# A change to a kernel

A Trainium2 kernel in Tile. Each change is traced through the code before it is run; then its result is given, and at the end why.

## The inputs

From the reference program:

~~~python
D_MODEL = 1024
BATCH = 1
SEQ = 2048
DEPTH = 1
CHUNK = 64
QBLK = 128
MIX_WIDTH = D_MODEL
DIFF_QK_DIM = 64
DIFF_V_DIM = 2 * DIFF_QK_DIM
DIFF_HEADS = (MIX_WIDTH // 2) // DIFF_V_DIM
SB_DIM = 64
SB_HEADS = (MIX_WIDTH // 2) // SB_DIM
NUM_BUCKETS = 32
MAX_DISTANCE = 128
D_FF = ((8 * D_MODEL + 3 * 256 - 1) // (3 * 256)) * 256
EPS = 1e-6
DIFF_Q_COLS = DIFF_HEADS * 2 * DIFF_QK_DIM
DIFF_V_COLS = DIFF_HEADS * DIFF_V_DIM
SB_COLS = SB_HEADS * SB_DIM
IN_COLS = 2 * DIFF_Q_COLS + DIFF_V_COLS + 3 * SB_COLS
SPLIT_POINTS = (DIFF_Q_COLS, 2 * DIFF_Q_COLS, 2 * DIFF_Q_COLS + DIFF_V_COLS,
                2 * DIFF_Q_COLS + DIFF_V_COLS + SB_COLS,
                2 * DIFF_Q_COLS + DIFF_V_COLS + 2 * SB_COLS)
kernel_name = "hymba_diffattn_stickbreaking_block"
_drawn_inputs = setup_inputs
def setup_inputs(seed: int = 0) -> dict:
    key = jax.random.key(seed)
    ks = jax.random.split(key, 20)
    f32 = jnp.float32
    def gain(k, shape):
        return 1.0 + 0.05 * jax.random.normal(k, shape, f32)
    return {
        "x": jax.random.normal(ks[0], (BATCH, SEQ, D_MODEL), f32),
        "norm1_w": gain(ks[1], (DEPTH, D_MODEL)),
        "w_in": jax.random.normal(ks[2], (DEPTH, D_MODEL, IN_COLS), f32) * D_MODEL ** -0.5,
        "q_norm_w": gain(ks[3], (DEPTH, DIFF_QK_DIM)),
        "k_norm_w": gain(ks[4], (DEPTH, DIFF_QK_DIM)),
        "lambda_q1": 0.1 * jax.random.normal(ks[5], (DEPTH, DIFF_QK_DIM), f32),
        "lambda_k1": 0.1 * jax.random.normal(ks[6], (DEPTH, DIFF_QK_DIM), f32),
        "lambda_q2": 0.1 * jax.random.normal(ks[7], (DEPTH, DIFF_QK_DIM), f32),
        "lambda_k2": 0.1 * jax.random.normal(ks[8], (DEPTH, DIFF_QK_DIM), f32),
        "diff_out_norm_w": gain(ks[9], (DEPTH, DIFF_V_DIM)),
        "sb_out_norm_w": gain(ks[10], (DEPTH, SB_DIM)),
        "w_out": jax.random.normal(ks[11], (DEPTH, MIX_WIDTH, D_MODEL), f32) * MIX_WIDTH ** -0.5,
        "norm2_w": gain(ks[12], (DEPTH, D_MODEL)),
        "w_gate": jax.random.normal(ks[13], (DEPTH, D_MODEL, D_FF), f32) * D_MODEL ** -0.5,
        "w_up": jax.random.normal(ks[14], (DEPTH, D_MODEL, D_FF), f32) * D_MODEL ** -0.5,
        "w_down": jax.random.normal(ks[15], (DEPTH, D_FF, D_MODEL), f32) * D_FF ** -0.5,
        "rel_bias": 0.5 * jax.random.normal(ks[16], (NUM_BUCKETS, DIFF_HEADS), f32),
    }
def setup_inputs(seed=0):
    import zlib
    import numpy as np
    out = dict(_drawn_inputs(seed))
    spreads = {}
    factors = {'lambda_q1': 8.0, 'lambda_k2': 3.289}
    for name, (base, spread) in spreads.items():
        noise = np.random.default_rng([zlib.crc32(name.encode()), seed]).standard_normal(out[name].shape)
        drawn = base * np.exp(spread * noise) if base else spread * noise
        out[name] = __import__('jax').numpy.asarray(drawn.astype(out[name].dtype))
    for name, factor in factors.items():
        out[name] = (out[name] * factor).astype(out[name].dtype)
    return out
~~~

## The kernel

This version passes the check below. Parts that the changes do not touch are left out, as marked.

~~~python
# ... lines 1 to 5 stand in the diff
import concourse.tile as tile
from concourse import mybir
from concourse.masks import make_identity
F32 = mybir.dt.float32
F16 = mybir.dt.float16
BF16 = mybir.dt.bfloat16
I32 = mybir.dt.int32
# ... lines 13 to 15 left out
PSUM = bass.MemoryType.PSUM
DRAM = bass.MemoryType.DRAM
S, D, P = 2048, 1024, 128
NT, KT, NC = S // P, D // P, S // 512
FF = 2816
NFG = FF // 256
EPS = 1e-6
LAM0 = 0.8 - 0.6 * math.exp(0.0)
# ... lines 24 to 29 stand in the diff
WT = (4, 7, 10)
LAG0, LAG, PF, CD, CS, LO = 0, 8, 8, 1.0, 1.0, 0.5
KW = {"A": 1.0, "D": 1.0, "P": 1.0}
AHEAD = 2
AHN = 0
QB, KB, ZB, AB, SB, PD = 4, 7, 9, 6, 3, 5
XL = (0, 4, 5, 1, 2, 6, 3)
CU = 3
WE = "AP"
LE, SE, AE = "DP", "D", "P"
def rel_onehot():
    rel = np.arange(383) - 255
    n = np.abs(rel)
    with np.errstate(divide="ignore"):
        nf = np.maximum(n, 1).astype(np.float32)
        large = 8 + (np.log(nf / np.float32(8)) / np.float32(math.log(16.0)) * np.float32(8)).astype(np.int32)
    large = np.minimum(large, 15)
    b = (rel > 0).astype(np.int32) * 16 + np.where(n < 8, n, large)
    oh = np.zeros((32, 384), np.float32)
# ... lines 49 to 61 stand in the diff
        load = {"A": 0.0, "D": 0.0, "P": 0.0}
        def note(e, ns):
            load[e] += ns * KW[e]
        def pick(**cost):
            e = min(cost, key=lambda k: load[k] + cost[k] * KW[k])
# ... lines 67 to 71 left out
        def to16(dst, src, n, engines="ADP", psum=False):
            cost = {"A": 0.84 * n + 110, "D": (1.05 if psum else 0.53) * n + 70, "P": 1.1 * n + 80}
            e = pick(**{k: cost[k] for k in engines})
            if e == "A":
                ACT.copy(dst, src)
            elif e == "D":
                DVE.tensor_copy(dst, src)
            else:
                POOL.tensor_scalar(dst, src, 1.0, 0.0, op0=ALU.mult, op1=ALU.add)
        def tt(dst, a_, b_, op, n, engines="DP"):
            cost = {"D": 1.15 * n + 70, "P": 2.45 * n + 80}
            e = pick(**{k: cost[k] for k in engines})
            (DVE if e == "D" else POOL).tensor_tensor(dst, a_, b_, op)
        def pri(k):
# ... lines 86 to 92 stand in the diff
        def nm(s):
            uid[0] += 1
            return f"{s}{uid[0]}"
        def c1(n=1, name="c"):
            t = cp.tile([P, n], F32, name=nm(name))
# ... lines 98 to 103 stand in the diff
            DVE.tensor_scalar(o[:], a_[:], b_[:], c, op0=ALU.mult, **({} if c is None else {"op1": ALU.mult}))
        def pow2(m, r, p):
            DVE.tensor_scalar(m, m, 1.0e-18, None, op0=ALU.max)
            DVE.tensor_scalar(r.bitcast(I32), m.bitcast(I32), EXPM, EXPM, op0=ALU.bitwise_and, op1=ALU.bitwise_xor)
            DVE.tensor_scalar(p.bitcast(I32), m.bitcast(I32), EXPM, None, op0=ALU.bitwise_and)
        def gain_row(src, n, name, pool=None):
            t = (pool or cp).tile([P, n], F32, name=name, bufs=1)
            ACT.dma_start(t[:], src.partition_broadcast(P))
            return t
        def absmax(dst, src):
            DVE.tensor_reduce(dst, src, op=ALU.max, axis=AX.X, apply_absolute_value=True)
        def rstd(dst, ss, mul, eps):
            n = dst.shape[-1]
            if n > 1:
                ACT.activation(dst, ss, AF.Identity, bias=eps, scale=mul)
            else:
                DVE.tensor_scalar(dst, ss, mul, eps, op0=ALU.mult, op1=ALU.add)
            POOL.tensor_tensor(dst, dst, mhalf[:, :n], ALU.pow)
        def norm_gain(src, w):
            if src is not None:
                SP.dma_start(w, src.partition_broadcast(P))
            m, r, p, r4 = c1(), c1(), c1(), c1()
            absmax(m[:], w)
            pow2(m[:], r[:], p[:])
# ... lines 128 to 138 stand in the diff
            DVE.tensor_scalar(r.bitcast(I32), p.bitcast(I32), EXPM, None, op0=ALU.bitwise_xor)
        def across(dst, pt, cols, where=None):
            k = len(cols)
            with where or nullcontext():
                for j, c in enumerate(cols):
                    PE.matmul(pt[:, P * j : P * j + P], lhsT=c.to_broadcast([P, P]), rhs=id32[:], start=True, stop=True)
            DVE.tensor_reduce(dst, pt[:, : P * k], op=ALU.max, axis=AX.X)
        def scale_begin(pieces, junk=None):
            m0 = sm.tile([P, 4], F32, tag="m0", name=nm("m0"))
            for j, pc in enumerate(pieces):
# ... lines 149 to 169 left out
        def split_weight(hi, lo, st, n, sW, engines="P"):
# ... lines 171 to 185 left out
        def x_ops(xn, xt, half, j, bufs, engines="ADP", tte="DP"):
            def put(o, src):
# ... lines 188 to 192 left out
                SP.dma_start(xcd[half][o : o + k, :, j, :].rearrange("o p n -> p o n"), x16[:, : 1024 * k].rearrange("p (o n) -> p o n", o=k))
            put(0, xn[0])
            yield
# ... lines 196 to 199 left out
            yield
            put(2, xn[1])
            yield
# ... lines 203 to 216 stand in the diff
            dif = s16p.tile([P, P], F16, name="dif", bufs=1)
            DVE.tensor_scalar(dif[:], id32[:], -1.0, None, op0=ALU.mult)
            DVE.tensor_tensor(dif[:, 1:], id32[:, : P - 1], id32[:, 1:], ALU.subtract)
            edge = s16p.tile([P, P], F16, name="edge", bufs=1)
            DVE.memset(edge[:], 0.0)
            DVE.tensor_copy(edge[:, 0:1], id32[:, P - 1 : P])
            diag = s16p.tile([P, 512], F16, name="diag", bufs=1)
            DVE.memset(diag[:], 0.0)
            DVE.tensor_scalar(diag[:, 512 - P :], id32[:], CUM, None, op0=ALU.mult)
            def z4():
                return zp.tile([P, 1028], F32, tag="z4", bufs=ZB, name=nm("z4"))
            def fetch_w(g):
                st = pp.tile([P, KT, 384], F32, tag="wst", bufs=1, name=nm("wst"))
                c0 = (0 if g < 4 else 1536) + 128 * (g % 4)
                for j in range(3):
                    src = a["w_in"][0, :, c0 + 512 * j : c0 + 512 * j + 128].rearrange("(k p) n -> p k n", p=P)
# ... lines 233 to 241 left out
            r_1, p_1, _ = norm_gain(None, w1[:, :D])
            @pri("lw")
            def load_w(g, st=None):
                first = st is not None
# ... lines 246 to 256 left out
                for k in range(0, KT, kn):
                    ks = slice(k, k + kn)
# ... lines 259 to 278 left out
            def proj_tile(G, xt):
# ... lines 280 to 282 left out
                for kt in range(KT):
                    for xi, wi in ((0, 0), (0, 1), (1, 0)):
                        last = PE.matmul(pj[:, :384], lhsT=xv[:, xi, kt, :], rhs=G["w"][:, wi, kt, :], start=n == 0, stop=n == 23)
# ... lines 286 to 290 left out
            def proj_turned(G, xt, pq, pv, r):
                xv = xt[:].rearrange("p (s k n) -> p s k n", s=2, k=KT)
                for c in range(3):
                    n = 0
                    for kt in range(KT):
                        for xi, wi in ((0, 0), (0, 1), (1, 0)):
                            w_, x_ = G["w"][:, wi, kt, 128 * c : 128 * c + 128], xv[:, xi, kt, :]
                            o = pv[:, P * r : P * r + P] if c == 2 else pq[:, 256 * c + P * r : 256 * c + P * r + P]
                            last = PE.matmul(o, lhsT=x_ if c == 2 else w_, rhs=w_ if c == 2 else x_, start=n == 0, stop=n == 23)
# ... lines 300 to 303 left out
            def turned_out(G, pq, pv, qT, kT, v, j, t):
# ... lines 305 to 315 left out
                for m in range(2):
                    h, o = slice(64 * m, 64 * m + 64), slice(64 - 64 * m, 128 - 64 * m)
                    SP.dma_start(kT[o, m].rearrange("p t n -> p (t n)"), yk[0][h].rearrange("p t n -> p (t n)"))
                    for c in (0, 2):
                        SP.dma_start(qT[o, 2 - c + m].rearrange("p t n -> p (t n)"), qT[h, c + m].rearrange("p t n -> p (t n)"))
            def raw_v(G, t):
                r = t % 8
                return G["r"][t // 8].bitcast(F16)[:, 256 * r : 256 * r + 256].rearrange("p (h s e) -> p h s e", h=2, s=2)
            def raw_out(G, src, k, t):
                r = (t + 1 - k) % 8
                rv = G["r"][t // 8].bitcast(F16)[:, 256 * r : 256 * (r + k)].rearrange("p (t h s e) -> p t h s e", t=k, h=2, s=2)
                split_psum(rv[:, :, :, 0, :], rv[:, :, :, 1, :], src.rearrange("p (t h e) -> p t h e", t=k, h=2), P * k)
            @pri("po")
            def steps_out(G, t, after=None):
# ... lines 330 to 336 stand in the diff
                            PE.matmul(d[:, u - t + 1], lhsT=edge[:], rhs=raw_v(G, u - 1)[:, :, s, :], start=False, stop=False, skip_group_check=True)
                    PE.matmul(d, lhsT=dif[:], rhs=rv[:, :, :, 1, :], start=False, stop=True, skip_group_check=True)
                vv = G["v"][t // 4][:, t % 4 - 1 : t % 4 + 1, :].rearrange("p t (h s e) -> p t h s e", h=2, s=2)
                split_psum(vv[:, :, :, 0, :], vv[:, :, :, 1, :], d, 256, 1.0)
            def split_psum(hi, lo, src, n, sc=2.0 ** -11):
                if pick(A=0.84 * n + 60, D=1.05 * n + 70) == "A":
                    ACT.mul(hi, src, sc)
                else:
                    DVE.tensor_scalar(hi, src, sc, None, op0=ALU.mult)
# ... lines 346 to 348 left out
            def proj_out(g, G, pj, B, t):
                st, v, raw = B
# ... lines 351 to 365 left out
            def proj_batch(g, G, B):
                st, v, raw = B
                qT, kT = new_qk()
                if g < 4:
# ... lines 370 to 382 left out
                    for o in range(2):
                        src = rq[:, :, 2 * o : 2 * o + 2, :]
                        d = st[:, 2 * o : 2 * o + 2].rearrange("p c t s e -> p t c s e")
                        to16(d[:, :, :, 0, :], src, 512)
                        tt(d[:, :, :, 1, :], src, d[:, :, :, 0, :], ALU.subtract, 512)
                for T, c in ((qT[:, 2:4], 0), (kT[:], 2)):
                    SP.dma_start_transpose(T.rearrange("p c t n -> p (c t) n"), st[:, c : c + 2].rearrange("p c t s e -> p (c t s e)"))
                for o in (0, 64):
# ... lines 391 to 398 stand in the diff
                    else:
                        xt = pp.tile([P, 2 * D], F16, tag="xt", bufs=3, name=nm("xt"))
                        SP.dma_start(xt[:], xs[t])
                    if t % 4 == 0:
                        v = sp.tile([P, 4, 256], F16, tag="v", bufs=KB, name=nm("v"))
                        G["v"].append(v)
                    if g >= 4 and t % 8 == 0:
                        G["r"].append(bias[:].rearrange("p h n -> p (h n)") if (g, t) in ((5, 0), (6, 8)) else pp.tile([P, 4, 256], F32, tag="raw", name=nm("vr"))[:].rearrange("p t n -> p (t n)"))
                    if turned(g):
                        if t % 4 == 0:
                            qT, kT = new_qk()
                            G["q"].append(qT)
                            G["k"].append(kT)
                        if t % 2 == 0:
                            pq, pv_ = (psj.tile([P, 512], F32, tag="pj", name=nm("pj")) for _ in range(2))
                        end = proj_turned(G, xt, pq, pv_, t % 2)
                        if t % 2 == 0 and t:
                            steps_out(G, t - 1, end)
                        if t % 2 == 1:
                            turned_out(G, pq, pv_, qT, kT, v, t % 4, t)
                        if t == NT - 1:
                            steps_out(G, t)
                        yield
                        continue
                    if t % 4 == 0:
                        st = pp.tile([P, 4, 4, 2, 64], F16, tag="st", name=nm("st"))
                        raw = pp.tile([P, 4, 256], F32, tag="raw", name=nm("raw")) if g < 4 else None
                    pj, end = proj_tile(G, xt)
                    if g >= 4 and t % 2 == 0 and t:
                        steps_out(G, t - 1, end)
                    proj_out(g, G, pj, (st, v, raw), t)
                    if g >= 4 and t == NT - 1:
                        steps_out(G, t)
                    if t % 4 == 3:
                        proj_batch(g, G, (st, v, raw))
                    yield
            @pri("spl")
            def split_t(src, n, he="ADP", le="DP", wide=None, g=0):
# ... lines 437 to 442 left out
                if wide is not None and g < NG - 2 and wide % 4 == 3:
                    aT = pp.tile([P, 4, 4, 2, 64], F16, tag="st", name=nm("aT"))[:].rearrange("p c t s e -> p (c t) (s e)")
                else:
                    aT = sp.tile([P, 16, P], F16, tag="aT", bufs=AB, name=nm("aT"))
# ... lines 447 to 449 left out
            def finish(g, G, i, k, yp, ssum=None):
# ... lines 451 to 480 left out
                note("D", 350 * k + 200)
                SP.dma_start(ms[i - k + 1 : i + 1, :, g, :].rearrange("i p n -> p i n"), mo[:, :k].rearrange("p i s n -> p i (s n)"))
            def fq(g, i):
                k = 2 if g == NG - 1 else 4
                return (i % k, k)
            @pri("sc")
            def score_chunk(G, sc, i, q, m, w):
                terms = ((2 + m, m), (m, m))
                for o, (a_, b_) in enumerate(terms):
# ... lines 490 to 500 stand in the diff
                def probs(i):
                    L = (i + 1) * 128
                    near = max(0, i - 1) * 128
                    nb = i // 8 + 1
                    zs = [[], []]
                    if i % 4 == 0:
                        sums[0] = sm.tile([P, 4, 2], F32, tag="sums", bufs=3, name=nm("sums"))
                    su = sums[0][:, i % 4, :]
                    mx = sm.tile([P, 2, 8], F32, tag="mx", name=nm("mx"))
                    for m in range(2):
                        nx = 0
                        for b in range(nb):
                            n = min(1024, L - 1024 * b)
                            z = z4()
                            for c in range((n + 511) // 512):
                                lo, hi = 512 * c, min(512 * c + 512, n)
# ... lines 517 to 551 left out
                def values(i, aTs, ssum):
                    r, k = fq(g, i)
                    if r == 0:
                        ypd[0] = ps.tile([P, 512], F32, tag="yp", name=nm("yp"))
                    yp = ypd[0]
# ... lines 557 to 560 left out
                held = []
# ... lines 562 to 570 left out
            def sb_attn(g, G):
                last = {}
                front = []
# ... lines 574 to 576 left out
                def stage_a(i, m, b):
# ... lines 578 to 582 left out
                    for c in range((n - 1) // 512, -1, -1):
                        lo, hi = 512 * c, min(512 * c + 512, n)
# ... lines 585 to 598 left out
                        carry = om[:, lo : lo + 1]
                        note("A", 0.85 * w + 250)
                        note("D", 2.1 * w + 150)
                    if i == 0:
                        DVE.memset(om[:, n : n + 1], 0.0)
                        DVE.tensor_tensor(be[:, :n], be[:, :n], om[:, 1 : n + 1], ALU.mult)
                        om = be
                    wide[0] += 1
# ... lines 607 to 613 stand in the diff
                    if i // k not in ypd:
                        ypd[i // k] = ps.tile([P, 512], F32, tag="yp", name=nm("yp"))
                    yp = ypd[i // k]
                    y0 = P * r + 64 * m
                    pv(G, yp, y0, aT, b, n, 128 * m, 64, r == 0 and m == 0 and b == i // 8, False, None if i else G["r"][0].bitcast(F16)[:, :256])
                    if b == 0 and i > 0:
                        for s in range(2):
                            PE.matmul(yp[:, y0 : y0 + 64], lhsT=idc[:], rhs=raw_v(G, i)[:, m, s, :], start=False, stop=r == k - 1 and m == 1 and s == 1, skip_group_check=True)
# ... lines 622 to 625 left out
                done = 0
                for i in range(NT):
                    if i % 4 == 0:
                        level()
                    for b in range(i // 8, -1, -1):
                        for m in range(2):
                            n, aT = stage_a(i, m, b)
# ... lines 633 to 645 left out
            def fresh(t):
# ... lines 647 to 669 left out
            def build_bias():
                oh, rb = z4(), z4()
                POOL.dma_start(oh[0:32, 0:384], a["onehot"])
                POOL.dma_start(rb[0:32, 0:4], a["rel_bias"])
                rbb = rb[0:32, 512:1024].rearrange("p (h n) -> p h n", h=4)
                DVE.tensor_copy(rbb, rb[0:32, 0:4].unsqueeze(2).to_broadcast([32, 4, P]))
                for h in range(4):
                    pt = ps.tile([P, 512], F32, tag="yp", name=nm("bt"))
# ... lines 678 to 687 stand in the diff
            ahead, nq, nx = [], [], [0, 0]
            feed(0)
            Gs = {0: load_w(0, st0)}
# ... lines 691 to 710 left out
            ml, rl, pl = c1(), c1(), c1()
# ... lines 712 to 725 left out
            absmax(mm0[:], mgain[:])
            mpt = psj.tile([P, 512], F32, tag="pj", name=nm("msc"))
            across(mm1[:], mpt, [mm0[:]])
# ... lines 729 to 737 stand in the diff
                            if t == WT[2]:
                                rp2.extend(norm_gain(a["norm2_w"], w2))
                            load_wo(WT.index(t))
# ... lines 741 to 747 stand in the diff
                    next(stream)
                    emitted[0] += 1
                if emitted[0] == NG * NT and len(wos) < 4:
                    for _ in stream:
# ... lines 752 to 754 left out
            def load_wo(n):
                if n in (0, 3):
                    t16 = pp.tile([P, 2 * KT * 384], F16, tag="w16", bufs=2, name=nm("wo"))
                    hi, lo = t16[:, :2048], t16[:, 2048:4096]
                    spare[13 if n == 0 else 14] = t16[:, 4096:6144]
                elif n == 1:
                    t16 = pp.tile([P, KT, 384], F32, tag="wst", bufs=1, name=nm("wo"))[:].rearrange("p k n -> p (k n)").bitcast(F16)
                    hi, lo = t16[:, :2048], t16[:, 2048:4096]
                    spare[12] = t16[:, 4096:6144]
                else:
                    hi, lo = (z4()[:, :1024].bitcast(F16) for _ in range(2))
                sts = [z4(), z4()]
                for q, st in enumerate(sts):
                    SP.dma_start(st[:, :D].rearrange("p (k n) -> p k n", k=4), a["w_out"][0, 512 * q : 512 * q + 512, 256 * n : 256 * n + 256].rearrange("(k p) n -> p k n", p=P))
                rW, pW, ko = c1(), c1(), c1()
                sW = weight_scale([st[:, :D] for st in sts], rW[:], pW[:], psj.tile([P, 512], F32, tag="pj", name=nm("osc")), hi[:, :D].bitcast(mybir.dt.bfloat16))
                for q, st in enumerate(sts):
# ... lines 772 to 784 stand in the diff
                    else:
                        xf = pp.tile([P, 4, 4, 2, 64], F16, tag="st", name=nm("xf"))[:].rearrange("p c t s e -> p (c t s e)").bitcast(F32)
                    SP.dma_start(xf, x[t * P : (t + 1) * P, :])
                    for h in range(2):
                        po = psj.tile([P, 512], F32, tag="pj", name=nm("po"))
                        for n in range(2):
                            q = 0
                            sl = slice(256 * n, 256 * n + 256)
                            for kt in range(KT):
# ... lines 794 to 805 left out
            held = []
            @pri("ox")
            def post(t, xf):
# ... lines 809 to 816 left out
                if t % 2 == 1:
                    for _ in x_ops([z[:, :D].rearrange("p (d n) -> p d n", d=2) for z in held], z4()[:, :D].rearrange("p (d n) -> p d n", d=2), t // 8, t % 8 // 2, lambda: s16p.tile([P, 2048], F16, tag="s16", bufs=SB, name=nm("x16"))[:]):
# ... lines 819 to 821 left out
            advance(NT - LAG0)
            for g in range(NG):
                advance(NT * g + (5 if g >= 4 else 4))
                for fr, i in (diff_attn if g < 4 else sb_attn)(g, Gs[g]):
                    advance(max(NT * g + min(4 * (i // 4 + 1) + (g >= 4), NT), int(NT * (g + 1 + fr) - (LAG * (1 - LF * fr * (g == NG - 1)) if g else LAG0 + (LAG - LAG0) * fr))))
                    while g == NG - 1 and len(wos) == 4 and outs < Gs[g].get("fin", 0) and (outs + 2) * (outs + 3) / 272 < fr - LO:
                        next(op)
                        outs += 1
# ... lines 830 to 835 stand in the diff
            xops = {}
            def open_x(os):
                for o in os:
                    xops[o] = ph2.enter_context(tc.tile_pool(name=f"xp{o}", bufs=1, reuse_waits="tile"))
            open_x(XL[:6])
            fd = ph2.enter_context(tc.tile_pool(name="fd", bufs=2, reuse_waits="tile"))
            pst_n = [0]
            def pst(t):
# ... lines 844 to 846 left out
                return psj.tile([P, 512], F32, tag="pj", name=nm(t))
# ... lines 848 to 850 left out
            front = [None]
            def behind():
# ... lines 853 to 864 left out
            def store(n):
                while len(unsaved) > n:
                    dst, w16 = unsaved.pop(0)
# ... lines 868 to 878 left out
            def load_ffn(half, fg, names, W):
                eng = "ADP" if fg == 0 else WE
# ... lines 881 to 969 left out
            def quad(wv, X, tag, bufs, c11, hooks):
                def at(n):
# ... lines 972 to 1056 left out
            def down(half, units, hs, last, hook=None):
                kd = units[-1][0]["kd"]
                nu = len(units)
                def prod(po, ao, wo, j, start=True):
                    for u, (W, act) in enumerate(units):
                        for q, (xi, wi) in enumerate(((0, 0), (0, 1), (1, 0))):
                            front[0] = PE.matmul(po[:], lhsT=act[:, ao, xi, 128 * j : 128 * j + 128], rhs=W["d"][:, wo, wi, :], start=start and u == 0 and q == 0, stop=u == nu - 1 and q == 2, skip_group_check=not start).ins
# ... lines 1064 to 1067 left out
                def first(j):
# ... lines 1069 to 1112 left out
                b16 = fd.tile([P, 7, 2, 512], F16, tag="wd", bufs=2, name=nm("b16"))[:].rearrange("p o s n -> p (o s n)")
# ... lines 1114 to 1134 left out
                    yield from x_ops([d2(z) for z in (xa, xb)], d2(xt), 1, j, bufs, "AP", "DP")
# ... lines 1136 to 1155 left out
            fp = ph2.enter_context(tc.tile_pool(name="fp", bufs=2, reuse_waits="tile"))
            hp = ph2.enter_context(tc.tile_pool(name="hp", bufs=1, reuse_waits="tile"))
# ... lines 1158 to 1180 left out
                def start(key, *args):
                    chains[key] = load_ffn(*args)
                    go(key)
# ... lines 1184 to 1246 left out
~~~

## The check

Each version is built for the chip and then run in the instruction-level simulator with its race detector on. The run must end, and the outputs must be finite and agree with the reference within bounds. A version can fail by a data race, a semaphore race, a deadlock, NaN or inf, wrong values, a read of memory that it has not written, or a refusal by the build. The simulator fills memory that was never written with NaN and refuses most reads of bytes that still belong to an earlier tile. Tile gives a tile its slot at its first write; tiles of one tag take their slots in the order in which the code first writes them, while other ready work may be reordered; a deadlock over slots is found when the kernel is built. The race detector takes semaphore waits and drains, with what follows from them, as order. Queue order serves between TensorE's matmuls and transposes, except in the row-tile case below; on another engine it does not order a compute instruction's write after an earlier compute instruction's read, whatever the distance. It also counts as data races, when nothing orders them, two engines on one PSUM bank and 32-partition quadrant, reads included; two matmuls from different row tiles of one tiling mode into one bank and quadrant; and two Pool instructions in which different Q7 cores both read or both write the same 16 partitions, the cores being counted from each operand's start partition. A wait on an engine's compute instruction covers its earlier compute instructions. Most reads of SBUF or PSUM bytes last written under another tensor's name are refused, padding included.

## Change 1, to the kernel above

~~~diff
--- before.py
+++ after.py
@@ -1,5 +1,7 @@
-from contextlib import ExitStack, nullcontext
+from bisect import insort
+from contextlib import ExitStack, contextmanager, nullcontext
 import functools
+import heapq
 import math
 import numpy as np
 import concourse.bass as bass
@@ -24,6 +26,9 @@
 EXPM = 0x7F800000
 MASKED = -1.0e30
 CUM = 8192.0
+LAT = {"T": 250.0, "A": 120.0, "D": 120.0, "P": 120.0, "S": 100.0}
+DMA_LAG = 2300.0
+PIECE, LOOK = 680.0, 60
 NG = 8
 PRI = {"sc": 0, "spl": 0, "pv": 0, "fin": 0, "pm": -200, "po": 0, "pb": 0, "lw": 0, "fr": 0, "at": 200, "ox": 0, "wm": 0}
 LF = 2.0
@@ -49,13 +54,359 @@
     oh[b, np.arange(383)] = 1.0
     oh[15, :383] -= 1.0
     return oh
+class Bank:
+    def __init__(self, rec, pool, shape, dtype, kw):
+        self.rec, self.pool, self.args, self.kw, self.tile = rec, pool, (shape, dtype), kw, None
+        tag = kw.get("tag")
+        self.slot = (id(pool), tag if tag is not None else kw["name"])
+        self.cap = kw.get("bufs", pool.bufs if tag is not None else 1)
+        self.psum = pool.psum
+        self.shape, self.dtype = tuple(shape), dtype
+        size = mybir.dt.size(dtype)
+        n = int(np.prod(shape[1:]))
+        self.idx = (np.arange(n, dtype=np.int32) * size).reshape(shape[1:])
+        self.owner = np.full((2, n * size // 2), -1, np.int32)
+        self.readers, self.ops, self.last, self.keep = [], set(), None, False
+    def real(self):
+        if self.tile is None:
+            self.tile = self.pool.pool.tile(*self.args, **self.kw)
+        return self.tile
+    def __getitem__(self, key):
+        return View(self, (0, self.shape[0]), self.idx, self.dtype, ())[key]
+class View:
+    def __init__(self, bank, part, idx, dtype, chain):
+        self.bank, self.part, self.idx, self.dtype, self.chain = bank, part, idx, dtype, chain
+    @property
+    def shape(self):
+        return (self.part[1] - self.part[0],) + self.idx.shape
+    def step(self, part, idx, dtype, *how):
+        return View(self.bank, part, idx, dtype, self.chain + (how,))
+    def real(self):
+        v = self.bank.real()
+        for name, args, kw in self.chain:
+            v = getattr(v, name)(*args, **kw)
+        return v
+    def __getitem__(self, key):
+        ks = key if isinstance(key, tuple) else (key,)
+        if ks == (slice(None),) and not self.chain:
+            return self.step(self.part, self.idx, self.dtype, "__getitem__", (key,), {})
+        a, b, _ = ks[0].indices(self.part[1] - self.part[0])
+        return self.step((self.part[0] + a, self.part[0] + b), self.idx[ks[1:]], self.dtype, "__getitem__", (key,), {})
+    def rearrange(self, pattern, **sizes):
+        def parse(side):
+            out, group = [], None
+            for w in side.replace("(", " ( ").replace(")", " ) ").split():
+                if w == "(":
+                    group = []
+                elif w == ")":
+                    out.append(group)
+                    group = None
+                elif group is None:
+                    out.append([w])
+                else:
+                    group.append(w)
+            return out
+        left, right = (parse(s)[1:] for s in pattern.split("->"))
+        dims = dict(sizes)
+        for g, n in zip(left, self.idx.shape):
+            known = int(np.prod([dims[w] for w in g if w in dims]))
+            for w in g:
+                if w not in dims:
+                    dims[w] = n // known
+        names = [w for g in left for w in g]
+        v = self.idx.reshape([dims[w] for w in names])
+        order = [w for g in right for w in g]
+        v = v.transpose([names.index(w) for w in order]).reshape([int(np.prod([dims[w] for w in g])) for g in right])
+        return self.step(self.part, v, self.dtype, "rearrange", (pattern,), sizes)
+    def bitcast(self, dtype):
+        a, b = mybir.dt.size(self.dtype), mybir.dt.size(dtype)
+        v = self.idx
+        if a > b:
+            v = (v[..., None] + np.arange(0, a, b, dtype=np.int32)).reshape(v.shape[:-1] + (-1,))
+        elif a < b:
+            v = v[..., :: b // a]
+        return self.step(self.part, v, dtype, "bitcast", (dtype,), {})
+    def unsqueeze(self, k):
+        return self.step(self.part, np.expand_dims(self.idx, k - 1), self.dtype, "unsqueeze", (k,), {})
+    def to_broadcast(self, shape):
+        return self.step(self.part, np.broadcast_to(self.idx, shape[1:]), self.dtype, "to_broadcast", (shape,), {})
+class Far:
+    def __init__(self, home, ap, box):
+        self.home, self.ap, self.box = home, ap, box
+        self.shape, self.dtype = ap.shape, ap.dtype
+    def real(self):
+        return self.ap
+    def rearrange(self, *a, **k):
+        return Far(self.home, self.ap.rearrange(*a, **k), self.box)
+class Scratch:
+    def __init__(self, tile, shape):
+        self.tile, self.shape, self.past = tile, shape, []
+    def __getitem__(self, key):
+        ks = key if isinstance(key, tuple) else (key,)
+        box = []
+        for d, n in enumerate(self.shape):
+            k = ks[d] if d < len(ks) else slice(None)
+            box.append(k.indices(n)[:2] if isinstance(k, slice) else (k, k + 1))
+        return Far(self, self.tile[key], box)
+class Pool:
+    def __init__(self, rec, pool, bufs, psum=False):
+        self.rec, self.pool, self.bufs, self.psum = rec, pool, bufs, psum
+    def tile(self, shape, dtype, **kw):
+        if self.rec.on:
+            return Bank(self.rec, self, shape, dtype, kw)
+        return self.pool.tile(shape, dtype, **kw)
+class Op:
+    __slots__ = ("n", "eng", "ns", "calls", "deps", "key", "dma", "table", "first", "last", "left", "users", "after", "psum", "out")
+    @property
+    def ins(self):
+        return self
+    def real(self):
+        return self.out.ins
+class Engine:
+    def __init__(self, rec, real, eng):
+        self.rec, self.engine, self.eng = rec, real, eng
+    def __getattr__(self, name):
+        f = getattr(self.engine, name)
+        def call(*args, **kw):
+            if self.rec.on:
+                return self.rec.note(self.eng, name, f, args, kw)
+            return f(*map(true, args), **{k: true(v) for k, v in kw.items()})
+        return call
+def true(v):
+    return v.real() if isinstance(v, (Bank, View, Far)) else v
+def width(v):
+    return int(np.prod(v.shape[1:]))
+class Recorder:
+    def __init__(self, tc):
+        self.tc, self.on, self.ops, self.boost, self.behind, self.open = tc, False, [], 0, [], None
+    @contextmanager
+    def high_priority(self, k):
+        if not self.on:
+            with self.tc.high_priority(k):
+                yield
+            return
+        self.boost += k
+        yield
+        self.boost -= k
+    @contextmanager
+    def issue_after(self, op):
+        if not self.on:
+            with self.tc.issue_after(op.real() if isinstance(op, Op) else op):
+                yield
+            return
+        self.behind.append(op)
+        yield
+        self.behind.pop()
+    def price(self, eng, name, args, kw):
+        dst = args[0]
+        src = args[1] if len(args) > 1 and hasattr(args[1], "shape") else dst
+        if eng == "S" or name.startswith("dma"):
+            size = int(np.prod(dst.shape)) * mybir.dt.size(dst.dtype)
+            if name == "dma_start_transpose":
+                return 1000 + 0.375 * width(src), 222.0 * width(src) / P, None
+            return {"S": 480, "A": 100, "P": 560}[eng], max(150.0, size / 300.0), None
+        n = max(width(dst), width(src))
+        if eng == "T":
+            if name == "transpose":
+                return 118, None, None
+            r = kw["rhs"]
+            return width(r) / 2.4 * (4 if r.dtype == F32 else 1) + 2, None, None
+        from_psum = isinstance(src, View) and src.bank.psum
+        if eng == "A":
+            f = args[2] if name == "activation" else None
+            t = 195 + 0.84 * n + (40 if f is not None else 0) + (190 if kw.get("accum_out") is not None else 0)
+            return t, None, {AF.Sigmoid: "s", AF.Exp: "e"}.get(f)
+        if eng == "D":
+            if name == "tensor_tensor_scan":
+                return 110 + 2.29 * n, None, None
+            if name == "tensor_tensor_reduce":
+                return 300 + 1.04 * n, None, None
+            if name == "memset":
+                return 100 + 0.5 * n, None, None
+            if n <= 16:
+                return 200, None, None
+            if name == "tensor_copy":
+                return 100 + (1.05 if from_psum else 0.6) * n, None, None
+            if name == "tensor_scalar":
+                return (290 if kw.get("accum_out") is not None else 150) + (1.05 if from_psum else 0.6) * n, None, None
+            if name in ("tensor_tensor", "scalar_tensor_tensor") and not from_psum:
+                return 130 + 1.35 * n, None, None
+            return 150 + 1.07 * n, None, None
+        if n <= 16:
+            return (420 + 165 * n if name == "tensor_tensor" else 400), None, None
+        return ((170 + 2.0 * n) if name == "tensor_tensor" else 120 + 1.2 * n), None, None
+    def note(self, eng, name, f, args, kw):
+        writes, reads = [args[0]], [v for v in args[1:] if isinstance(v, (Bank, View, Far))]
+        if name == "tensor_tensor_reduce":
+            writes.append(reads.pop())
+        for k, v in kw.items():
+            if isinstance(v, (Bank, View, Far)):
+                (writes if k == "accum_out" else reads).append(v)
+        ns, dma, table = self.price(eng, name, args, kw)
+        deps = {o.n for o in self.behind}
+        psum = None
+        for v in reads:
+            self.touch(v, deps, None)
+        for v in writes:
+            self.touch(v, deps, self.ops)
+            if eng == "T":
+                psum = v.bank
+        g = self.open
+        if psum is not None and psum.last is not None:
+            deps.add(psum.last.n)
+        if g is not None and eng == "T" and g.psum is psum and g.ns + ns <= PIECE and max(deps, default=-1) <= g.n:
+            op = g
+            deps.discard(g.n)
+            op.ns += ns
+            op.deps |= deps
+            op.calls.append((f, args, kw))
+        else:
+            op = Op()
+            op.n, op.eng, op.ns, op.calls, op.deps, op.key = len(self.ops), eng, ns, [(f, args, kw)], deps, len(self.ops) - self.boost
+            op.dma, op.table, op.psum, op.out = dma, table, psum, None
+            self.ops.append(op)
+            if eng == "T":
+                self.open = op
+        if psum is not None:
+            psum.last = op
+        for v in reads:
+            self.mark(v, op, False)
+        for v in writes:
+            self.mark(v, op, True)
+        return op
+    def where(self, v):
+        v = v if isinstance(v, View) else v[:]
+        u = v.idx.reshape(-1) // 2
+        if mybir.dt.size(v.dtype) == 4:
+            u = np.concatenate((u, u + 1))
+        return slice(v.part[0] // 64, (v.part[1] - 1) // 64 + 1), u
+    def touch(self, v, deps, write):
+        if isinstance(v, Far):
+            for o, box, w in v.home.past:
+                if (write is not None or w) and all(a < d and c < b for (a, b), (c, d) in zip(box, v.box)):
+                    deps.add(o)
+            return
+        if not isinstance(v, (Bank, View)):
+            return
+        b = v if isinstance(v, Bank) else v.bank
+        if b.ops:
+            deps.add(min(b.ops))
+        h, u = self.where(v)
+        own = np.unique(b.owner[h][:, u])
+        deps.update(int(o) for o in own if o >= 0)
+        if write is not None:
+            lo, hi = u.min(), u.max()
+            mask = None
+            for o, rh, ru, rl, rm in b.readers:
+                if rm < lo or rl > hi or rh.stop <= h.start or h.stop <= rh.start or o in deps:
+                    continue
+                if mask is None:
+                    mask = np.zeros(b.owner.shape[1], bool)
+                    mask[u] = True
+                if mask[ru].any():
+                    deps.add(o)
+    def mark(self, v, op, write):
+        if isinstance(v, Far):
+            v.home.past.append((op.n, v.box, write))
+            return
+        if not isinstance(v, (Bank, View)):
+            return
+        b = v if isinstance(v, Bank) else v.bank
+        b.ops.add(op.n)
+        h, u = self.where(v)
+        if write:
+            b.owner[h, u] = op.n
+        else:
+            b.readers.append((op.n, h, u, u.min(), u.max()))
+        if b not in self.banks:
+            self.banks[b] = None
+    def start(self):
+        self.on, self.ops, self.banks = True, [], {}
+    def order(self):
+        ops = self.ops
+        for o in ops:
+            o.deps.discard(o.n)
+            o.users, o.left, o.first, o.last, o.after = [], len(o.deps), [], [], 0.0
+        for o in ops:
+            for d in o.deps:
+                ops[d].users.append(o)
+        queue, room, held = {}, {}, {}
+        for b in sorted(self.banks, key=lambda b: min(b.ops)):
+            b.first = ops[min(b.ops)]
+            b.first.first.append(b)
+            queue.setdefault(b.slot, []).append(b)
+            room[b.slot] = b.cap
+            held[b] = len(b.ops)
+            for o in b.ops:
+                ops[o].last.append(b)
+        events = [(0.0, n, "ready", o) for n, o in enumerate(ops) if not o.left]
+        heapq.heapify(events)
+        count = len(ops)
+        ready = {e: [] for e in "TADPS"}
+        free = dict.fromkeys(ready, True)
+        ring, table, done = 0.0, None, []
+        def can(o):
+            return all(b in queue[b.slot][: room[b.slot]] for b in o.first)
+        while events:
+            now = events[0][0]
+            while events and events[0][0] <= now:
+                _, _, kind, o = heapq.heappop(events)
+                if kind == "ready":
+                    insort(ready[o.eng], o, key=lambda o: o.key)
+                elif kind == "idle":
+                    free[o] = True
+                else:
+                    for b in o.last:
+                        held[b] -= 1
+                        if not held[b] and not b.keep:
+                            room[b.slot] += 1
+                    for u in o.users:
+                        u.left -= 1
+                        u.after = max(u.after, now + (0 if u.eng == o.eng else LAT[o.eng]))
+                        if not u.left:
+                            count += 1
+                            heapq.heappush(events, (u.after, count, "ready", u))
+            for e in ready:
+                if not free[e]:
+                    continue
+                o = next((o for o in ready[e][:LOOK] if can(o)), None)
+                if o is None:
+                    continue
+                for b in o.first:
+                    queue[b.slot].remove(b)
+                    room[b.slot] -= 1
+                ready[e].remove(o)
+                done.append(o)
+                free[e] = False
+                ns = o.ns
+                if o.table is not None and o.table != table:
+                    table = o.table
+                    ns += 1300
+                end = now + ns
+                if o.dma is not None:
+                    ring = max(ring, now) + o.dma
+                    end = max(ring, now + ns + DMA_LAG)
+                count += 2
+                heapq.heappush(events, (now + ns, count - 1, "idle", e))
+                heapq.heappush(events, (end, count, "end", o))
+        assert len(done) == len(ops), (len(done), len(ops), [(e, [(o.n, o.calls[0][0].__name__) for o in r[:3]]) for e, r in ready.items()])
+        self.span = now
+        return done
+    def issue(self):
+        done = self.order()
+        self.on = False
+        with self.tc.manual_schedule():
+            for o in done:
+                for f, args, kw in o.calls:
+                    o.out = f(*map(true, args), **{k: true(v) for k, v in kw.items()})
 def block(tc, a, out):
     nc = tc.nc
-    PE, ACT, DVE, POOL, SP = nc.tensor, nc.scalar, nc.vector, nc.gpsimd, nc.sync
+    rec = Recorder(tc)
+    PE, ACT, DVE, POOL, SP = (Engine(rec, e, c) for e, c in ((nc.tensor, "T"), (nc.scalar, "A"), (nc.vector, "D"), (nc.gpsimd, "P"), (nc.sync, "S")))
     top = ExitStack()
     with top:
-        cp = top.enter_context(tc.tile_pool(name="cp", bufs=1))
-        sm = top.enter_context(tc.tile_pool(name="sm", bufs=8))
+        cp = Pool(rec, top.enter_context(tc.tile_pool(name="cp", bufs=1)), 1)
+        sm = Pool(rec, top.enter_context(tc.tile_pool(name="sm", bufs=8)), 8)
         dr = top.enter_context(tc.tile_pool(name="dr", bufs=1, space=DRAM))
         x = a["x"][0]
         uid = [0]
@@ -86,7 +437,7 @@
             def deco(f):
                 @functools.wraps(f)
                 def g(*args):
-                    with tc.high_priority(PRI[k]) if PRI[k] else nullcontext():
+                    with rec.high_priority(PRI[k]) if PRI[k] else nullcontext():
                         return f(*args)
                 return g
             return deco
@@ -98,6 +449,7 @@
             return t
         id32 = cp.tile([P, P], F32, name="id32")
         make_identity(nc, id32[:])
+        rec.start()
         mhalf = c1(16, "mh")
         DVE.memset(mhalf[:], -0.5)
         def times(o, a_, b_, c=None):
@@ -128,11 +480,11 @@
             DVE.tensor_scalar(r4[:], r[:], 4.0, None, op0=ALU.mult)
             DVE.tensor_scalar(w, w, r4[:], None, op0=ALU.mult)
             return r, p, r4
-        xs = dr.tile([NT, P, 2 * D], F16, name="xs")
-        hd = dr.tile([NT, P, D], F32, name="hd")
-        split = dr.tile([NFG, 3, P, 7 * 2 * 512], F16, name="split")
-        xcd = [dr.tile([7, P, 4, D], F16, name=f"xcd{h}") for h in range(2)]
-        ms = dr.tile([NT, P, KT, 256], F16, name="ms")
+        xs = Scratch(dr.tile([NT, P, 2 * D], F16, name="xs"), [NT, P, 2 * D])
+        hd = Scratch(dr.tile([NT, P, D], F32, name="hd"), [NT, P, D])
+        split = Scratch(dr.tile([NFG, 3, P, 7 * 2 * 512], F16, name="split"), [NFG, 3, P, 7 * 2 * 512])
+        xcd = [Scratch(dr.tile([7, P, 4, D], F16, name=f"xcd{h}"), [7, P, 4, D]) for h in range(2)]
+        ms = Scratch(dr.tile([NT, P, KT, 256], F16, name="ms"), [NT, P, KT, 256])
         def exponents(m, r, p):
             DVE.tensor_scalar(p.bitcast(I32), m.bitcast(I32), 1, EXPM, op0=ALU.logical_shift_right, op1=ALU.bitwise_and)
             DVE.tensor_scalar(p, p, 2.0 ** 64, None, op0=ALU.mult)
@@ -203,14 +555,14 @@
             put(4, xt)
             yield
             put(6, xn[0][:, 0:1])
-        psj = top.enter_context(tc.tile_pool(name="psj", bufs=2, space=PSUM, side="right"))
+        psj = Pool(rec, top.enter_context(tc.tile_pool(name="psj", bufs=2, space=PSUM, side="right")), 2, True)
         pjs = ExitStack()
-        pp = pjs.enter_context(tc.tile_pool(name="pp", bufs=2, side="right"))
+        pp = Pool(rec, pjs.enter_context(tc.tile_pool(name="pp", bufs=2, side="right")), 2)
         with ExitStack() as ph1:
-            sp = ph1.enter_context(tc.tile_pool(name="sp", bufs=2))
-            ps = ph1.enter_context(tc.tile_pool(name="ps", bufs=2, space=PSUM))
-            zp = ph1.enter_context(tc.tile_pool(name="zp", bufs=1))
-            s16p = ph1.enter_context(tc.tile_pool(name="s16p", bufs=1))
+            sp = Pool(rec, ph1.enter_context(tc.tile_pool(name="sp", bufs=2)), 2)
+            ps = Pool(rec, ph1.enter_context(tc.tile_pool(name="ps", bufs=2, space=PSUM)), 2, True)
+            zp = Pool(rec, ph1.enter_context(tc.tile_pool(name="zp", bufs=1)), 1)
+            s16p = Pool(rec, ph1.enter_context(tc.tile_pool(name="s16p", bufs=1)), 1)
             bias = s16p.tile([P, 4, 256], F32, name="bias", bufs=1)
             idc = s16p.tile([P, P], F16, name="idc", bufs=1)
             DVE.tensor_scalar(idc[:], id32[:], CUM, None, op0=ALU.mult)
@@ -330,7 +682,7 @@
                 r = (t - 1) % 8
                 rv = G["r"][t // 8].bitcast(F16)[:, 256 * r : 256 * (r + 2)].rearrange("p (t h s e) -> p t h s e", t=2, h=2, s=2)
                 d = ps.tile([P, 512], F32, tag="sc", bufs=4, name=nm("sd"))[:, :256].rearrange("p (t h e) -> p t h e", t=2, h=2)
-                with tc.issue_after(after) if after is not None else nullcontext():
+                with rec.issue_after(after) if after is not None else nullcontext():
                     PE.matmul(d, lhsT=dif[:], rhs=rv[:, :, :, 0, :], start=True, stop=False, skip_group_check=True)
                     for u in range(max(t - 1, 1), t + 1):
                         for s in range(2):
@@ -391,8 +743,8 @@
                     SP.dma_start(qT[o : o + 64, 0:2].rearrange("p c t n -> p (c t n)"), qT[64 - o : 128 - o, 2:4].rearrange("p c t n -> p (c t n)"))
                 G["q"].append(qT)
                 G["k"].append(kT)
-            def proj(g, G, fresh=None):
-                for t in range(NT):
+            def proj(g, G, fresh=None, t0=0):
+                for t in range(t0, NT):
                     if fresh is not None:
                         feed(t)
                         xt = ahead.pop(0)
@@ -490,11 +842,12 @@
                     last = PE.matmul(sc[:, : 128 * w].rearrange("p (t n) -> p t n", n=P), lhsT=G["q"][i // 4][:, a_, i % 4, :], rhs=G["k"][q][:, b_, 0:w, :], start=o == 0, stop=o == len(terms) - 1)
                 return last.ins
             @pri("pv")
-            def pv(G, yp, y0, aT, b, n, o, wd, start, stop, raw=None):
+            def pv(G, yp, y0, aT, b, n, o, wd, start, stop, raw=None, at=None):
                 nb = n // P
                 for j in range(nb):
                     v = G["v"][2 * b + j // 4][:, j % 4, :] if raw is None else raw
-                    for q, (a_, v_) in enumerate(((j, o), (j, o + wd), (nb + j, o))):
+                    h_, l_ = (j, nb + j) if at is None else at[j]
+                    for q, (a_, v_) in enumerate(((h_, o), (h_, o + wd), (l_, o))):
                         PE.matmul(yp[:, y0 : y0 + wd], lhsT=aT[:, a_, :], rhs=v[:, v_ : v_ + wd], start=start and j == 0 and q == 0, stop=stop and j == nb - 1 and q == 2, skip_group_check=True)
             def diff_attn(g, G):
                 @pri("at")
@@ -607,7 +960,7 @@
                     return n, split_t(om[:, :n], n, "A", "P", wide[0] if g < NG - 1 else None, g)
                 ypd = {}
                 def stage_b(i, m, b, n, aT):
-                    with tc.issue_after(front[-1]):
+                    with rec.issue_after(front[-1]):
                         stage_c(i, m, b, n, aT)
                 def stage_c(i, m, b, n, aT):
                     r, k = fq(g, i)
@@ -678,10 +1031,10 @@
                     PE.matmul(pt[:, :384], lhsT=rbb[:, h, :], rhs=oh[0:32, 0:384], start=True, stop=True)
                     bt = z4()
                     DVE.tensor_copy(bt[:, :384], pt[:, :384])
-                    bd = dr.tile([P, 384], F32, name=nm("bd"))
+                    bd = Scratch(dr.tile([P, 384], F32, name=nm("bd")), [P, 384])
                     POOL.dma_start(bd[:], bt[:, :384])
-                    ap = bd[:]
-                    skew = bass.AP(tensor=ap.tensor, offset=ap.offset + 127, ap=[[383, P], [1, 256]])
+                    ap = bd[:].ap
+                    skew = Far(bd, bass.AP(tensor=ap.tensor, offset=ap.offset + 127, ap=[[383, P], [1, 256]]), [(0, P), (0, 384)])
                     POOL.dma_start(bias[:, h, :], skew)
                 DVE.tensor_scalar(bias[:], bias[:], ikz[:], None, op0=ALU.mult)
                 DVE.memset(bias[0:64, :, 192:256], MASKED)
@@ -729,9 +1082,9 @@
             pow2(mm1[:], r_m[:], p_m[:])
             DVE.tensor_scalar(r_m[:], r_m[:], 16.0, None, op0=ALU.mult)
             DVE.tensor_scalar(mgain[:], mgain[:], r_m[:], None, op0=ALU.mult)
-            def proj_stream():
-                for g in range(NG):
-                    for t, _ in enumerate(proj(g, Gs[g], fresh if g == 0 else None)):
+            def proj_stream(g0, t0):
+                for g in range(g0, NG):
+                    for t, _ in enumerate(proj(g, Gs[g], fresh if g == 0 else None, t0 if g == g0 else 0), t0 if g == g0 else 0):
                         if g == 0 and t == 0:
                             build_bias()
                         if g == NG - 1 and t in WT:
@@ -741,7 +1094,7 @@
                         if t == PF and g + 1 < NG:
                             Gs[g + 1] = load_w(g + 1)
                         yield
-            stream = proj_stream()
+            stream = proj_stream(0, 0)
             emitted = [0]
             def advance(n):
                 while emitted[0] < min(n, NG * NT):
@@ -772,13 +1125,15 @@
                     o = slice(D * q, D * q + D)
                     split_weight(hi[:, o], lo[:, o], st[:, :D], D, sW, "AP")
                 times(ko, pW, p_m, 2.0 ** -16)
+                for z in (hi, lo):
+                    z.bank.keep = True
                 wos.append([z.rearrange("p (k n) -> p k n", k=KT) for z in (hi, lo)])
                 kos.append(ko)
             w2 = bias[:].rearrange("p h n -> p (h n)")
             def out_proj():
                 for t in range(NT):
                     mt = pp.tile([P, 2 * D], F16, tag="xt", bufs=3, name=nm("mt"))[:].rearrange("p (k n) -> p k n", k=KT)
-                    with tc.high_priority(PRI["wm"]) if PRI["wm"] else nullcontext():
+                    with rec.high_priority(PRI["wm"]) if PRI["wm"] else nullcontext():
                         mts.append(SP.dma_start(mt, ms[t]))
                     if t in spare:
                         xf = spare[t].bitcast(F32)
@@ -830,6 +1185,7 @@
             while outs < 12:
                 next(op)
                 outs += 1
+            rec.issue()
         with ExitStack() as ph2:
             ps2 = ph2.enter_context(tc.tile_pool(name="ps2", bufs=2, space=PSUM, reuse_waits="tile"))
             fw = ph2.enter_context(tc.tile_pool(name="fw", bufs=2, reuse_waits="tile"))
~~~

### Trace

1. Hunks in order.
- Imports: `insort`, `contextmanager`, `heapq`.
- Constants `LAT`, `DMA_LAG`, `PIECE, LOOK = 680.0, 60`.
- New classes: `Bank`/`View` defer a tile and track 2-byte owners per 64-partition half; `Far`/`Scratch` track DRAM boxes; `Recorder` records, list-schedules and replays under `tc.manual_schedule()`.
- Engines and pools `cp`, `sm` wrapped; `pri` uses `rec.high_priority`.
- `rec.start()` after `make_identity`.
- `xs`, `hd`, `split`, `xcd`, `ms` become `Scratch`.
- `psj`, `pp`, `sp`, `ps`, `zp`, `s16p` wrapped.
- `steps_out` and `stage_b` use `rec.issue_after`.
- `proj(t0=0)`, `pv(at=None)`, `proj_stream(0, 0)`: new parameters.
- `bd` becomes `Scratch`, `skew` a `Far`.
- `load_wo` sets `keep` on `hi`, `lo`.
- `rec.issue()` ends phase 1.

2. New parameters. With `t0 = 0` and `g0 = 0`, both loops cover t = 0..15 and g = 0..7. With `at is None`, `h_, l_ = j, nb + j` rebuilds `((j, o), (j, o + wd), (nb + j, o))`. The printed call passes eleven arguments, so `at` stays None.

3. Does the wrapper accept each call form? `note` takes `args[0]` as the destination, and all printed calls pass it positionally. `price` reads `kw["rhs"]`, a keyword in every printed matmul. `id32` is made before `rec.start()`, so it is a real tile: `note` leaves it out of `reads` and `true` passes it through. External APs are skipped likewise. `View.__getitem__` needs a slice first; printed uses such as `kT[o, m]` have one. `proj_turned` returns `last`, and `Op.ins` returns the `Op`, which has `.n`. The left-out lines cannot be tested for other forms.

4. Read after write. A write sets `b.owner[h, u] = op.n`, and a read adds every owner of its units. For fp32, `np.concatenate((u, u + 1))` covers both halves. A write to 32 partitions, as `oh[0:32, 0:384]`, claims the whole half 0..63. It could hide an earlier writer, but `touch` also makes each write depend on the previous owner, so the chain holds. `b.readers` is never cleared, so later writes follow every overlapping read. DRAM: `xs[t]` gives box (t, t+1) × full × full, and `skew` carries the full box of `bd`, so its load depends on `POOL.dma_start(bd[:], ...)`. The replay is therefore a valid program order for the data.

5. Merging of TensorE pieces. A matmul joins `g` only if `max(deps, default=-1) <= g.n`. Could a non-PE op recorded in between be overtaken? If the new matmul reads what that op wrote, or overwrites what it read, the op's number exceeds `g.n` and a new `Op` opens. If the op only reads the bank, its data came from `g` or earlier, at other columns. No cycle forms, because merged deps are all below `g.n`.

6. Accumulation flags. The Trainium skill, "PSUM — Partial Sum Buffer", states that a first matmul clears the written bits of the whole bank on its quadrants, so matmul order inside one tile matters. `deps.add(psum.last.n)` chains all matmuls of one tile in recorded order. `proj_tile`: N = 384 costs 162 ns, four fit in 680, so 24 matmuls become 6 chained pieces. `yp` in `stage_c` keeps `start` at `r == 0 and m == 0 and b == i // 8` first. Other tiles may interleave between pieces, but each 512-fp32 tile is its own bank. Two engines on one bank are still ordered by Tile's tracker, provided that `manual_schedule` keeps semaphore assignment; its body is not printed.

7. Slot model. `can(o)` demands `b in queue[b.slot][: room[b.slot]]`. With room 1 only the head passes. With room 2 the second tile may start before the first, so first writes of one tag can swap against the recorded order. `real()` creates tiles lazily, so the replay order becomes the code order Tile sees. A slot returns only at the "end" of the last op of a bank, which lies earlier in `done` than the first op of the tile that takes it. Live tiles per tag never exceed `cap` along `done`. Caps match the printed tags: `z4` 9, `v` 7, `aT` 6, `xt` 3, `pj` and `yp` 2, `sc` 4.

8. Tiles that outlive phase 1. `held[b]` counts only recorded ops, so a bank used after `rec.issue()` looks free early. Here `outs` reaches 12, t = 0..11 are recorded, and t = 12..15 run later. `keep` covers the `wo` banks and with them `spare[12]`, `spare[13]` and `spare[14]`, which are the same `t16` banks. n = 0 and 3 take both `w16` slots and n = 1 the single `wst` slot; each sits last in its queue. `WT = (4, 7, 10)` loads n = 0, 1, 2 at g = 7, after the last `load_w(7)` at g = 6, t = 8. n = 2 holds two `z4` tiles of pool `zp`, leaving 7 of 9, and `zp` closes with `ph1`. The lines that use `wos` after that point are left out. The `held` pair in `post` empties at odd t, so after t = 11 none is pending, unless `post` lags in the unseen lines.

9. Can the list scheduler stall? Candidates are `ready[e][:LOOK]`, sorted by `key`. If the 60 lowest keys on an engine all wait for slots, while the op that frees them sits at 61, events run out and `assert len(done) == len(ops)` fires. Blocked ops are only first writes. `b.ops` adds a dependency on `min(b.ops)`, so later writers are not ready. First writes without inputs are mostly SP loads: `xt` loads for g ≥ 1 depend only on `xs[t]` from group 0. That gives 7 × 16 = 112 loads ready at once, 3 slots, plus `wst` and `z4` loads. These exceed 60.

10. What hides behind them? Keys follow recorded order, apart from the boosts of ±200. An SP op needed to free `xt` slot number k was likely recorded before load k + 3. That is not guaranteed, so step 9 needs the lowest-key test. The unfinished op of lowest key is normally at the front of its list and visible. It blocks only if a later-recorded op frees its slot. Such an op, for example a transpose in `proj_batch` or an `ms` store, is recorded a few tiles later, so only a few blocked `xt` loads have lower keys, far under 60. In-order queue admission with room above 1 lets a later tile take a slot early, but only from the first `room` entries, so the head always retains one. The stall is unlikely on the printed lines.

11. After `issue`, `self.on` is False. Engines unwrap through `true`, and `psj.tile` yields real tiles under tag `pj`. `split`, `hd` and `xcd` slices are `Far` objects supporting only indexing and `rearrange`; phase 2 uses are mostly left out. No tile sizes change.

12. Weighing. No printed line gives a fault on every schedule. The possible ones, in order met: an unsupported call form or the assert at build (steps 3, 9, 11), then a slot cycle around the kept tiles (step 8). The riskiest new access is the reordered matmul stream into a shared `yp` bank, closed by `deps.add(psum.last.n)`. The forecast is a pass, with a build refusal as the main alternative.

Verdict before the run: it passes the check (chance of passing: 62 in 100).

### Result

The version passed the check.

## Why change 1 passed

A near version deadlocked:

~~~text
DeadlockException: Deadlock detected!
Tile z42141_149 (needed by I-150, InstMemset from kernel.py::399) is waiting for a slot of tag 'z4' of pool 'zp' (bufs=9); all of that tag's slots are held by z41508_139, z41513_141, z41824_145, z41829_147, z42_98, z43_104, z44_143, z457_102, z458_122.
If the tiles on a line above must be live at the same time, raise bufs= for their tag or give some of them another tag.
  line 1597, in kernel: with tile.TileContext(nc, schedule_with_timeline_sim=True) as tc:
~~~

From that version to this one:

~~~diff
--- before.py
+++ after.py
@@ -290,4 +290,6 @@
             return
         b = v if isinstance(v, Bank) else v.bank
+        if b.ops:
+            deps.add(min(b.ops))
         h, u = self.where(v)
         own = np.unique(b.owner[h][:, u])
~~~

The weak point is the slot model. `order` charges a slot to one op, `b.first = ops[min(b.ops)]`, and `can` tests only `o.first`. Tile gives the slot at the first write, the check's rule, and `issue` replays in the order of `done`. The two agree only if `b.first` is issued before every other access to its tile. `if b.ops: deps.add(min(b.ops))` in `touch` forces that.

Without these lines, a memset of columns that no earlier op touched has no dependency. It passes `can` with an empty `o.first` and takes a real slot that the model has not counted.

The message fits. The names are `z4` plus a counter: tile 2141 is already needed by I-150, an InstMemset. Four of the nine holders are late tiles (1508, 1513, 1824, 1829), beside five early ones. Pairs 5 apart and about 316 between groups likely point to `DVE.memset(om[:, n : n + 1], 0.0)` under `i == 0`, for m = 0 and 1; the allocation of `om` is not printed. Four hoisted tiles and five early ones fill `bufs=9`, and the fifth memset waits.

Before the change the memset stood in code order behind its tile's other writes. The chip: not run.

The trace in hindsight. The forecast was right. Its stated reason missed the deciding risk: step 12 ranked the `yp` matmul order highest. Step 7 decided the case, and its claim that live tiles "never exceed `cap` along `done`" holds, but only through `deps.add(min(b.ops))`. Step 9 cited that dependency only for the `LOOK` window.

Step 11 is false in part: "`Far` objects supporting only indexing and `rearrange`". `Far` has `real` and `rearrange` but no indexing; indexing belongs to `Scratch`.

Steps 3, 6, 8 and 11 rested on unprinted lines, step 10 on an estimate. The pass settles, for this build and simulator run, the call forms, the assert, the kept tiles and the ordering under `manual_schedule`.

To carry over. When a change reorders Tile instructions under its own slot count, check that the op charged with a tile's slot is issued before every other access to that tile. Test it on a write without inputs, such as a memset of columns nothing else has touched.
